# A change to a kernel

A Trainium2 kernel in raw Bass. Each change is traced through the code before it is run; then its result is given, and at the end why.

## The inputs

From the reference program:

~~~python
D_MODEL = 1024
BATCH = 1
SEQ = 256
DEPTH = 2
GRID_W = 64
CTX_LEN = 256
N_EVEN = (DEPTH + 1) // 2
N_ODD = DEPTH // 2
EPS = 1e-6
ROPE_HEAD_DIM = 64
ROPE_FREQS = ROPE_HEAD_DIM // 4
ROPE_BASE = 10000.0
SC_WIDTH = D_MODEL // 2
DA_HEADS = 4
DA_HEAD_DIM = ROPE_HEAD_DIM
DA_V_DIM = 2 * DA_HEAD_DIM
DA_QK_WIDTH = DA_HEADS * 2 * DA_HEAD_DIM
DA_WIDTH = DA_HEADS * DA_V_DIM
Q_BLOCK = 128
EVEN_SPLITS = (SC_WIDTH, 2 * SC_WIDTH, 3 * SC_WIDTH, 3 * SC_WIDTH + DA_QK_WIDTH, 3 * SC_WIDTH + 2 * DA_QK_WIDTH)
EVEN_IN = 3 * SC_WIDTH + 2 * DA_QK_WIDTH + DA_WIDTH
EVEN_OUT = SC_WIDTH + DA_WIDTH
POOL_WINDOWS = (2, 4, 8, 16)
POOL_RADII = tuple(w // 2 for w in POOL_WINDOWS)
POOL_GROUPS = 4
POOL_WIDTH = D_MODEL // 2
POOL_GROUP_DIM = POOL_WIDTH // POOL_GROUPS
RET_HEADS = 4
RET_QK_DIM = ROPE_HEAD_DIM
RET_V_DIM = 2 * RET_QK_DIM
RET_QK_WIDTH = RET_HEADS * RET_QK_DIM
RET_WIDTH = RET_HEADS * RET_V_DIM
RET_CHUNK = 128
ODD_OUT = POOL_WIDTH + RET_WIDTH
TOP_K = 4
def setup_inputs(seed=0):
    out = dict(first_inputs(seed))
    for name, value in second_inputs(seed + 1).items():
        if name != "x":
            out[name + "_2"] = value
    return out
def setup_inputs(seed=0):
    import zlib
    import numpy as np
    out = dict(_drawn_inputs(seed))
    spreads = {}
    factors = {'da_q_norm': 5.52,
     'da_k_norm': 4.811,
     'da_lq1': 7.666,
     'da_lk1': 8.0,
     'da_lq2': 6.449,
     'da_lk2': 8.0,
     'da_subln_g': 2.728,
     'pool_scale': 3.641,
     'ret_gn_g': 6.269,
     'ffn_conv_b': 8.0,
     'g_post_mix_2': 2.937,
     'attn_norm_w_2': 2.945,
     'hgrn_lb_2': 3.703,
     'hgrn_norm_w_2': 6.402,
     'g_post_ffn_2': 4.393,
     'b_router_2': 4.231,
     'b_gu_2': 8.0,
     'b_down_2': 8.0}
    for name, (base, spread) in spreads.items():
        noise = np.random.default_rng([zlib.crc32(name.encode()), seed]).standard_normal(out[name].shape)
        drawn = base * np.exp(spread * noise) if base else spread * noise
        out[name] = __import__('jax').numpy.asarray(drawn.astype(out[name].dtype))
    for name, factor in factors.items():
        out[name] = (out[name] * factor).astype(out[name].dtype)
    return out
~~~

## The kernel

This version passes the check below. Parts that the changes do not touch are left out, as marked.

~~~python
from contextlib import ExitStack
import numpy as np
import concourse.bass as bass
from concourse import mybir
ALU = mybir.AluOpType
ACT = mybir.ActivationFunctionType
AX = mybir.AxisListType
F32 = mybir.dt.float32
I32 = mybir.dt.int32
P = 128
D = 1024
DC = D // P
S = 256
T2 = 512
FFN = 2816
FC = FFN // P
# ... lines 17 to 21 left out
RING = 12
NARROW = 7
SLOT = 2048
GUC = 8
# ... lines 26 to 81 left out
def program(nc, xin, vec, tab, late, brouter, mod_w, ev_w_in, ev_w_out, od_w_in, od_w_out, pool_w,
            ffn_w_up, ffn_w_down, w_ada, w_in2, w_out2, w_router, w_gu, w_down, out):
    with ExitStack() as ctx:
        def sb(name, shape, dt=F32):
            return ctx.enter_context(nc.sbuf_tensor(name, shape, dt))
        def sem(name):
            return ctx.enter_context(nc.semaphore(name))
        wring = sb("wring", [P, RING, SLOT])
        xT = sb("xT", [P, DC, T2])
        hT = sb("hT", [P, DC, T2])
        big = sb("big", [P, 24, T2])
        tmp = sb("tmp", [P, 6, T2])
        vecs = sb("vecs", [P, NV])
        tabs = sb("tabs", [P, NT])
# ... lines 96 to 101 stand in the diff
        topi = sb("topi", [P, 8], mybir.dt.uint32)
        wr = sb("wr", [P, DC, NE])
        itab = rows.rearrange("p a b -> p (a b)")[:, 0:3 * (MAXB + 1)].bitcast(I32).rearrange("p (r b) -> p r b", r=3)
        bank = [ctx.enter_context(nc.psum_tensor(f"bank{i}", [P, 512], F32)) for i in range(8)]
        def V(name, a=0, b=None):
            at, n = VOFF[name]
            return vecs[:, at + a:at + (n if b is None else b)]
# ... lines 109 to 129 left out
        w_full = [sem(f"w_full{i}") for i in range(RING)]
        w_used = sem("w_used")
        names = {}
        def G(name):
            if name not in names:
                names[name] = sem(name)
            return names[name]
# ... lines 137 to 140 left out
        places = []
        ring_now = [range(RING)]
        ring_use = [[0, -1] for _ in range(RING)]
        handed_back = {}
        def place(pieces=1):
            i = min(ring_now[0], key=lambda i: ring_use[i][1])
            uses, last = ring_use[i]
# ... lines 148 to 150 left out
        def full(eng, key):
            b, n = turn[key]
            eng.wait_ge(bank_full[b], n + 1)
            return bank[b]
        def freed(eng, key):
            b, n = turn[key]
            eng.wait_ge(bank_free[b], n + 1)
# ... lines 158 to 160 left out
        def colsrc(w, c0, n=256, k0=0, k1=8):
            return (w[128 * k0:128 * k1, c0:c0 + n].rearrange("(k p) n -> p k n", p=P), (k1 - k0) * n)
        UNITS = [(h, qt) for h in range(4) for qt in range(4)]
        A2 = [(0, (0, 2, 4, 6)), (0, (1, 3, 5, 7)), (1, (0, 2)), (1, (1, 3)), (1, (4, 6)), (1, (5, 7))]
        NORM = [(0, 0, T2), (0, 3, T2), (1, 0, T2), (1, 3, S), (2, 0, S), (2, 3, S)]
# ... lines 166 to 237 left out
        NPAIR = FC
# ... lines 239 to 241 left out
        PART = [[wring[:, NARROW + 4, 768 * i + S * x:768 * i + S * x + S] for x in range(3)] for i in range(2)]
        COUT = [tmp[:, 4:6, :], big[:, 22:24, :]]
        DSUM = [wring[:, 4 + i, :].rearrange("p (k s) -> p k s", k=8) for i in range(3)]
        DPROD = {}
# ... lines 246 to 248 left out
        def down_banks(p):
            return [bank[(5 * p + x) % 8][:, 0:S] for x in range(5)]
        PRODUCTS = {}
        order = 0
        for i in range(NPAIR + 1):
            for name in ("first", "b22", "t2", "t1", "b21", "t3", "t4"):
                who = i - 1 if name == "b22" else i
                if 0 <= who < NPAIR:
                    order += 1
                    PRODUCTS[who, name] = order
# ... lines 259 to 270 stand in the diff
            def mm(o, l, r, start, stop, inc=None):
                ins = pe.matmul(o, l, r, start=start, stop=stop, skip_group_check=True)
                if inc is not None:
                    ins.then_inc(inc, 1)
                elif pending[0]:
                    ins.then_inc(w_used, 1)
                    pending[0] -= 1
                return ins
            def claim(key, b=None):
                if b is None:
                    b = ringbank[0] % 4
                    ringbank[0] += 1
                turn[key] = (b, turns[b])
                if turns[b]:
                    pe.wait_ge(bank_free[b], turns[b])
                turns[b] += 1
                return bank[b], bank_full[b]
            def slot(src):
                stream.append(src)
                i, uses = place(len(src) if isinstance(src, list) else 1)
                pe.wait_ge(w_full[i], 16 * (uses + 1))
                return wring[:, i, :]
            def done():
                pending[0] += 1
            def stat(key, mat, srcs, waits, b=None):
                bk, fl = claim(key, b)
                for i, s in enumerate(srcs):
                    waits(i)
                    last = i == len(srcs) - 1
                    mm(bk[:, 0:s.shape[-1]], mat, s, i == 0, last, fl if last else None)
# ... lines 301 to 307 stand in the diff
            def hwait(n, c):
                if DC * n + c + 1 > seen[0]:
                    seen[0] = DC * n + c + 1
                    pe.wait_ge(G("h_ready"), seen[0])
            def modulation(m, part):
                w = (mod_w[0], mod_w[1], w_ada[0])[m].rearrange("(p t) n -> p t n", t=8)
                bk, fl = claim(("mr", m, part), 7)
                for s in range(4):
                    ws = slot((w[:, 2 * s:2 * s + 2, D * part:D * part + D], 2048)).rearrange("p (k n) -> p k n", k=2)
                    for k in range(2):
                        t = 2 * s + k
                        for g in range(4):
# ... lines 320 to 328 stand in the diff
            def project(keys, src, n, T, wait=True, first=0, tok0=0):
                ws = slot(src).rearrange("p (k n) -> p k n", k=8)
                for cc, key in enumerate(keys):
                    bk, fl = claim(key)
                    for k in range(DC):
                        if wait:
                            hwait(n, k)
                        mm(bk[:, 0:T], ws[:, k, P * cc:P * cc + P], hT[:, k, tok0:tok0 + T],
                           k == 0, k == DC - 1, fl if k == DC - 1 else None)
                done()
            def project_rows(tag, w, c0, n, tiles, cols=range(2)):
                for s in cols:
                    ws = slot(colsrc(w, c0 + 256 * s)).rearrange("p (k n) -> p k n", k=8)
# ... lines 342 to 348 left out
            def contract(tag, w, srcs, T, waits, behind=None):
                ng = (len(srcs) + 7) // 8
                for pair in range(4):
                    b2 = [claim((tag, 2 * pair + cc)) for cc in range(2)]
                    for g in range(ng):
                        k0, k1 = 8 * g, min(8 * g + 8, len(srcs))
                        ws = slot(colsrc(w, 256 * pair, 256, k0, k1)).rearrange("p (k n) -> p k n", n=256)
                        for cc in range(2):
                            for k in range(k0, k1):
                                if pair == 0 and cc == 0:
                                    waits(k)
                                last = k == len(srcs) - 1
# ... lines 361 to 375 left out
            def ffn_seven():
# ... lines 377 to 389 left out
                def late():
                    last_product(NPAIR - 1)
                def last_product(i):
                    pe.wait_ge(G("st_c22"), i + 1)
                    product(i, "b22", pair_banks(i)[2], weights(own[i], 1, 1), hsum(3))
                    done()
                for i in range(NPAIR):
                    x0, x1, y0, y1 = pair_banks(i)
                    if i < 2:
# ... lines 399 to 404 stand in the diff
                        pe.wait_ge(G("st_out"), i - 1)
                        pe.wait_ge(G("st_c11"), i - 1)
# ... lines 407 to 421 left out
                    pe.wait_ge(G("st_u2"), i + 1)
                    if i == 0:
# ... lines 424 to 433 stand in the diff
                def group(p, g):
                    return [colsrc(w, 256 * p, 256, k0 + 4 * g, k0 + 4 * g + 4) for k0 in (0, 8)]
                def act(k0, th):
                    return [big[:, k0 + k, S * th:S * th + S] for k in range(8)]
                def run(p, name, o, mats, movs, start=False):
                    n = len(mats)
                    for k in range(n):
                        mm(o, mats[k], movs[k], start and k == 0, k == n - 1, G("dn_prod") if k == n - 1 else None)
                wsum = [WSUM[k // 4][:, :, k % 4, :] for k in range(8)]
                for p in range(4):
# ... lines 444 to 450 stand in the diff
                        return [wsum[k][:, t, :] for k in range(8)]
                    def direct(nh):
                        return [wd[:, k, P * nh:P * nh + P] for k in range(6)]
                    def kept(x):
                        return [DSUM[x][:, k, :] for k in range(8)]
                    if p == 0:
                        pe.wait_ge(G("st_out"), NPAIR - 1)
                        pe.wait_ge(G("st_c11"), NPAIR - 1)
# ... lines 459 to 470 stand in the diff
                    if p == 0:
                        pe.wait_ge(G("st_out"), NPAIR)
                        pe.wait_ge(G("st_c11"), NPAIR)
                    else:
# ... lines 475 to 492 stand in the diff
                pe.wait_ge(G("dn_c11"), 4)
# ... lines 494 to 496 left out
            modulation(0, 0)
            turn_rows(0, 0)
            modulation(0, 1)
            turn_rows(0, 1)
            bk, fl = claim("lam")
# ... lines 502 to 549 left out
            def fill(u, held):
                ws = held.rearrange("p (k n) -> p k n", k=8)
# ... lines 552 to 556 left out
                else:
                    part, j = FILL[u]
                    bk, fl = claim(("g", part, j))
                    for k in range(DC):
                        mm(bk[:, :], ws[:, k, P * (j % 2):P * (j % 2) + P], hT[:, k, :], k == 0, k == DC - 1,
                           fl if k == DC - 1 else None)
            for u in range(len(UNITS) + 2):
                if u < len(UNITS):
                    scores(u)
                    if u == 0:
                        held = slot(colsrc(win, 2560 + 256))
                    elif u >= 4 and u % 2 == 0:
                        part, j = FILL[u]
                        held = slot(colsrc(win, 512 * part + P * j))
# ... lines 571 to 597 stand in the diff
                freed(pe, key)
                bk, fl = claim(("rrot", i))
                mm(bk[:, 0:S], rotm, RK[i][:, 0:S] if i < 2 else RQ[i - 2], True, True, fl)
            def ret_scores(u):
# ... lines 602 to 604 left out
                bk, fl = claim(("ra", u), 4 + u % 2)
# ... lines 606 to 634 left out
            ws = slot((pool_w[0].rearrange("g c d -> c g d"), 512))
# ... lines 636 to 673 left out
            def a_pv(pair):
# ... lines 675 to 678 left out
                for i in range(len(hs)):
                    for kt in range(qt + 1):
                        for u, (bk, fl) in zip(pair, bks):
# ... lines 682 to 684 left out
                            last = i == len(hs) - 1 and kt == qt
# ... lines 686 to 807 left out
            def wslot(s, e):
                i, uses, last = places[base + s]
# ... lines 810 to 820 left out
            def gather(sels, inc):
                pe.wait_ge(G("m_sel"), sels)
                for tt in range(2):
                    for i in range(2):
                        last = tt == 1 and i == 1
# ... lines 826 to 835 left out
            def gate_up(ts, e, first=None):
                for t in ts:
                    ws = wslot(t, e)
# ... lines 839 to 847 left out
            def down(e):
                for s in range(4):
                    ws = wslot(GUC + s, e).rearrange("p (j n) -> p j n", j=2)
                    for j in range(2):
                        k = 2 * s + j
                        for i in range(2):
                            last = j == 1 and i == 1
# ... lines 855 to 916 left out
        def _(act):
            chain = [0]
            def link(ins):
                chain[0] += 1
                ins.then_inc(G("act_chain"), 1)
                act.wait_ge(G("act_chain"), chain[0])
            def A(o, i, f, **kw):
                return act.activation(o, i, f, **kw)
# ... lines 925 to 932 left out
            def norm_root(n, ready):
                m, part, T = NORM[n]
                if n in (0, 2, 4):
                    logs()
                for c in range(DC):
                    ready(c)
                    A(hT[:, c, 0:T], xT[:, c, 0:T], ACT.Square).then_inc(G("x_squared"), 1)
                rstd(("stat", n), tmp[:, 0, 0:T], D, T).then_inc(G("rstd"), 1)
            def norm_affine(n):
                m, part, T = NORM[n]
# ... lines 943 to 965 left out
            def ffn_seven():
                for i in range(NPAIR + 1):
                    if i < NPAIR:
                        act.wait_ge(G("st_prod"), PRODUCTS[i, "first"])
                        if i >= 2:
                            act.wait_ge(G("st_c22"), i - 1)
                        A(PART[i % 2][0], pair_banks(i)[0], ACT.Copy).then_inc(G("st_p1"), 1)
                    jj = (i - 1) // 2
                    if i % 2:
                        act.wait_ge(G("st_out"), i)
                        act.wait_ge(G("st_c11"), i)
                        for c in range(2):
                            j = 2 * jj + c
                            if j >= 4:
                                act.wait_ge(G("st_act"), j - 3)
                            A(tmp[:, j % 4, :], COUT[0][:, c, :], ACT.Identity, scale=V1("fcw_0", FC + j),
                              bias=V1("fcb_0", j)).then_inc(G("ffn_mid"), 1)
                    if i < NPAIR:
                        act.wait_ge(G("st_prod"), PRODUCTS[i, "b21"])
                        if i >= 2:
                            if i % 2:
                                act.wait_ge(G("st_act"), 2 * jj)
                            else:
                                act.wait_ge(G("st_conv"), i // 2)
                        A(COUT[i % 2][:, 0, 0:S], pair_banks(i)[0], ACT.Copy).then_inc(G("st_c11"), 1)
# ... lines 991 to 993 left out
                            A(tmp[:, j % 4, :], tmp[:, j % 4, :], ACT.Silu).then_inc(G("ffn_silu"), 1)
# ... lines 995 to 1010 stand in the diff
            act.wait_ge(G("vecs_in"), 16)
            act.wait_ge(G("cs_zero"), 1)
            A(cs[:, :, 0:2], V("cin").rearrange("p (t w) -> p t w", w=2), ACT.Silu)
            A(cs[:, :, 2], V("c2"), ACT.Silu).then_inc(G("cond"), 1)
# ... lines 1015 to 1017 left out
            take_rows(0, 0)
            take_rows(0, 1)
# ... lines 1020 to 1061 left out
            def copy_o(u):
                h, qt = UNITS[u]
                bk = full(act, ("o", u))
                release(A(Oh(h)[:, P * qt:P * qt + P], bk[:, 0:P], ACT.Copy), ("o", u))
            def copy_c(j):
                bk = full(act, ("g", 1, j))
                release(A(big[:, 20 + j, :], bk[:, :], ACT.Copy), ("g", 1, j))
            for u in range(len(UNITS) + 2):
                if u < len(UNITS):
                    exps(u)
                if u < 4:
# ... lines 1073 to 1080 stand in the diff
                    copy_o(u - 2)
            freed(act, ("o", len(UNITS) - 1))
            full(act, ("g", 0, 3))
            for h in range(4):
                A(hT[:, h, :], Oh(h), ACT.Square).then_inc(G("o_squared"), 1)
# ... lines 1086 to 1090 left out
            norm(2, lambda c: act.wait_ge(G("dn_res"), c + 1))
            act.dma_start(xT[:, 2:DC, S:T2], late.rearrange("p (k s) -> p k s", s=S)).then_inc(G("late_loaded"), 16)
            link(A(sm[:, 24:32], vecs[:, VOFF["decf"][0]:VOFF["decf"][0] + 8], ACT.Exp))
            link(A(sm[:, 24:32], sm[:, 24:32], ACT.Copy, scale=-1.0))
            def decay(h):
                if h:
                    act.wait_ge(G("rd_done"), h)
                else:
# ... lines 1099 to 1104 stand in the diff
                release(A(RK[i], bk[:, :], ACT.Copy), ("rk", i))
            decay(1)
            for i in range(2):
                bk = full(act, ("rq", i))
                release(A(RQ[i], bk[:, 0:S], ACT.Copy, scale=0.125), ("rq", i))
            decay(2)
            for s in range(2):
                for tt in range(4):
                    bk = full(act, ("v1", s, tt))
                    release(A(RV[tt][:, 256 * s:256 * s + 256], bk[:, 0:256], ACT.Copy), ("v1", s, tt))
# ... lines 1115 to 1234 left out
            rstd("post", tmp[:, 0, 0:S], D, S).then_inc(G("post_rstd"), 1)
# ... lines 1236 to 1255 left out
            def take_rows_x(n):
                act.wait_ge(G("m_rows"), n)
                A(XS, bank[7][:, :], ACT.Copy).then_inc(G("m_rows_out"), 1)
# ... lines 1259 to 1261 left out
            def take_act(n):
                act.wait_ge(G("m_at"), n)
                A(AC, bank[6][:, :], ACT.Copy).then_inc(G("m_ac"), 1)
            def take_g(n):
                act.wait_ge(G("m_gt"), n)
                A(SGT, bank[7][:, 0:S], ACT.Copy).then_inc(G("m_sgt"), 1)
# ... lines 1268 to 1281 left out
            for c in range(DC):
                A(hT[:, c, 0:S], bank[c // 2][:, S * (c % 2):S * (c % 2) + S], ACT.Square).then_inc(G("fin_sq"), 1)
# ... lines 1284 to 1287 left out
        def _(dve):
            chain = [0]
            v = dve
            def link(ins):
                chain[0] += 1
                ins.then_inc(G("dve_chain"), 1)
                dve.wait_ge(G("dve_chain"), chain[0])
            def TT(o, a, b, op):
                return v.tensor_tensor(o, a, b, op)
            def TS(o, a, s1, s2, op0, op1=None):
                return v.tensor_scalar(o, a, s1, s2, op0, op1) if op1 is not None else v.tensor_scalar(o, a, s1, None, op0)
            def STT(o, a, s1, b, op0, op1):
                return v.scalar_tensor_tensor(o, a, s1, b, op0, op1)
            MUL, ADD, SUB = ALU.mult, ALU.add, ALU.subtract
            def modulation(m, part):
                w = 2 if m < 2 else 1
                key = ("mod", m, part)
                bk = full(dve, key)
                mv = modv[:, m, 8 * part:8 * part + 8, :].rearrange("p (g i) w -> p g i w", i=2)
                bs = V(f"mod_b{m}", 8 * part, 8 * part + 8).rearrange("p (g i) -> p g i", i=2)
                tr = bk[:, 0:256].rearrange("p (i g w) -> p g i w", i=2, g=4)
                for x in range(w):
                    ins = TT(mv[:, :, :, x], tr[:, :, :, 2 if m == 2 else x], bs, ADD)
                release(ins, key)
                if part % 3 == 1:
                    freed(dve, key)
                    gain = (("n1_0", "n2_0"), ("n1_1", "n2_1"), ("gpm", "gpf"))[m][part // 3]
                    STT(gsc[:, 2 * m + part // 3, :, 0:w], modv[:, m, 8 * part:8 * part + 8, 0:w], 1.0,
                        V(gain).unsqueeze(2).to_broadcast([P, DC, w]), ADD, MUL).then_inc(G("gsc"), 1)
            def norm(n):
                T = NORM[n][2]
                dve.wait_ge(G("rstd"), n + 1)
                for c in range(DC):
                    TT(hT[:, c, 0:T], xT[:, c, 0:T], tmp[:, 0, 0:T], MUL).then_inc(G("x_scaled"), 1)
# ... lines 1322 to 1330 left out
            def ffn(l, T):
                for j in range(FC):
                    t = seg(tmp[:, j % 4, :], T)
                    bk = seg(full(dve, ("fa", l, j)), T)
                    dve.wait_ge(G("ffn_mid"), FC * l + j + 1)
# ... lines 1336 to 1338 left out
                    if j % 2:
                        for i in (j - 1, j):
                            bk = full(dve, ("fb", l, i))
                            dve.wait_ge(G("ffn_silu"), FC * l + i + 1)
# ... lines 1343 to 1346 left out
            def ffn_seven():
                def down_weight_sums(p, g):
                    at, uses, last = places[DPROD["slots", p] + g]
                    ws = wring[:, at, :].rearrange("p (h k n) -> p h k n", h=2, k=4)
                    b11, b12, b21, b22 = ws[:, 0, :, 0:P], ws[:, 0, :, P:], ws[:, 1, :, 0:P], ws[:, 1, :, P:]
# ... lines 1352 to 1355 left out
                    else:
                        dve.wait_ge(G("st_prod"), PRODUCTS[NPAIR - 2 + g, "t4"])
                    link(TT(t1, b12, b11, SUB))
                    link(TT(t2, b22, t1, SUB))
                    TT(t3, b22, b12, SUB)
# ... lines 1361 to 1366 stand in the diff
                    dve.wait_ge(G("st_act"), 2 * jj + 2)
                    link(TT(s1, a21, a22, ADD))
                    link(TT(s2, s1, a11, SUB))
                    TT(a21, a11, a21, SUB)
                    TT(s4, a12, s2, SUB).then_inc(G("dn_hsum"), 1)
# ... lines 1372 to 1399 stand in the diff
                def weight_sums(i):
                    at, uses, last = places[PAIR_SLOT[i]]
                    ws = wring[:, at, :].rearrange("p (k n) -> p k n", k=8)
                    b11, b12, b21, b22 = ws[:, 0:4, 0:P], ws[:, 0:4, P:], ws[:, 4:8, 0:P], ws[:, 4:8, P:]
                    t1, t2, t3, t4 = (WSUM[i % 2][:, t] for t in range(4))
                    dve.wait_ge(w_full[at], 16 * (uses + 1))
                    if i >= 2:
                        dve.wait_ge(G("st_prod"), PRODUCTS[i - 2, "t4"])
                    link(TT(t1, b12, b11, SUB))
                    link(TT(t2, b22, t1, SUB))
                    TT(t3, b22, b12, SUB)
                    TT(t4, t2, b21, SUB).then_inc(G("st_wsum"), 1)
                def hidden_sums():
# ... lines 1413 to 1417 left out
                    TT(HSUM[2], hT[:, 0:4, 0:S], hT[:, 0:4, S:T2], SUB).then_inc(G("st_hsum"), 1)
                    dve.wait_ge(G("st_hsum"), 1)
                    TT(HSUM[3], hT[:, 4:8, 0:S], HSUM[1], SUB).then_inc(G("st_hsum"), 1)
                def u2(i):
                    p1, q2, q3 = PART[i % 2]
                    dve.wait_ge(G("st_p1"), i + 1)
                    dve.wait_ge(G("st_prod"), PRODUCTS[i, "t2"])
                    TT(q2, pair_banks(i)[1], p1, ADD).then_inc(G("st_u2"), 1)
                def lower(i):
                    x0, x1, y0, y1 = pair_banks(i)
                    p1, q2, q3 = PART[i % 2]
                    dve.wait_ge(G("st_prod"), PRODUCTS[i, "t3"])
                    link(TT(q3, x1, p1, ADD))
                    TT(COUT[i % 2][:, 1, S:T2], y0, q3, ADD).then_inc(G("st_c22"), 1)
                    dve.wait_ge(G("st_prod"), PRODUCTS[i, "t4"])
                    TT(COUT[i % 2][:, 0, S:T2], q3, y1, SUB)
                def upper(i):
                    dve.wait_ge(G("st_prod"), PRODUCTS[i, "b22"])
                    TT(COUT[i % 2][:, 1, 0:S], pair_banks(i)[2], PART[i % 2][1], ADD).then_inc(G("st_out"), 1)
                def convolve(jj):
                    for c in range(2):
                        j = 2 * jj + c
                        t, co = seg(tmp[:, j % 4, :], T2), seg(COUT[0][:, c, :], T2)
# ... lines 1441 to 1444 left out
                def gate(jj):
                    dve.wait_ge(G("st_out"), 2 * jj + 2)
                    dve.wait_ge(G("st_c11"), 2 * jj + 2)
                    for c in range(2):
                        j = 2 * jj + c
                        dve.wait_ge(G("ffn_silu"), j + 1)
                        TT(big[:, j, :], tmp[:, j % 4, :], COUT[1][:, c, :], MUL).then_inc(G("st_act"), 1)
                dve.wait_ge(w_used, PAIR_SLOT["free"])
# ... lines 1453 to 1469 left out
                down_weight_sums(0, 1)
                upper(NPAIR - 1)
# ... lines 1472 to 1479 stand in the diff
            TT(sm[:, 32:36], V("hlb", 0, 4), V("hlb", 4, 8), SUB).then_inc(G("lb_diff"), 1)
            dve.wait_ge(G("tabs_in"), 16)
            norm(0)
            modulation(0, 0)
            modulation(0, 1)
            freed(dve, "lam")
            TS(sm[:, 4:5], sm[:, 2:3], sm[:, 3:4], LAM0, SUB, ADD).then_inc(G("lam"), 1)
            def qk_norm(c):
                dve.wait_ge(G("qk_rstd"), c + 1)
                STT(big[:, c, :], big[:, c, :], V("qg") if c < 4 else V("kg"), tmp[:, 2 + c % 2, :],
# ... lines 1490 to 1512 left out
            def att_p(u):
# ... lines 1514 to 1521 left out
                STT(e0, e0, sm[:, o + 4:o + 5], e1, MUL, SUB).then_inc(G("att_p"), 1)
            def conv_gates(part, j):
                cx, y = big[:, 20 + j, :], Yc(j)
                if part == 2:
# ... lines 1526 to 1532 left out
                    link(STT(yy[:, :, 0:S - 1], cc[:, :, 1:S], V1("scw", 8 + j), yy[:, :, 0:S - 1], MUL, ADD))
                elif part == 0:
# ... lines 1535 to 1537 left out
            for u in range(len(UNITS) + 1):
                if u < len(UNITS):
                    att_max(u)
                if u >= 1:
# ... lines 1542 to 1549 stand in the diff
                TS(Oh(h), Oh(h), 1.0 - LAM0, None, MUL).then_inc(G("o_normed"), 1)
            residual("wo0", 0, 2, T2)
            norm(1)
# ... lines 1553 to 1558 stand in the diff
                TS(MASKF[:, s_], C("rbase"), -128.0 * kt, 0.0, ADD, ALU.is_ge)
                TS(MASKB[:, s_], C("rbase"), -128.0 * kt, 0.0, ADD, ALU.is_le)
                link(TS(DISTB[:, s_], C("rbase"), -1.0, 128.0 * kt, MUL, ADD))
                TS(DISTB[:, s_], DISTB[:, s_], 0.0, None, ALU.max)
                c_ = slice(T2 + S * kt, T2 + S * kt + S)
                TS(DISTF[:, c_], C("rbase"), 256.0 - 128.0 * kt, None, ADD)
# ... lines 1565 to 1570 stand in the diff
                link(TT(EXPB[:, 0:T2], EXPB[:, 0:T2], MASKB, MUL))
                TT(RD[h], RD[h], EXPB, ADD).then_inc(G("rd_done"), 1)
# ... lines 1573 to 1788 left out
            def activate(n):
# ... lines 1790 to 1795 left out
                STT(LI, LI, 1.0, GL, ADD, MUL).then_inc(G("m_prod"), 1)
# ... lines 1797 to 1833 left out
        def _(sp):
            sp.dma_start(xT[:, :, :], xin).then_inc(G("x_loaded"), 16)
            n0 = MOE["slot0"]
            def load(n, src, w, at=0):
                i = places[n][0]
                sp.dma_start(wring[:, i, at:at + w] if len(src.shape) == 2 else
                             wring[:, i, at:at + w].rearrange("p (k n) -> p k n", k=src.shape[1]),
                             src).then_inc(w_full[i], 16)
            def wait_free(n):
                i, uses, last = places[n]
                if last >= 0:
                    sp.wait_ge(w_used, last + 1)
                if (last + 1, i) in handed_back:
                    if handed_back[last + 1, i]:
                        sp.wait_ge(G("st_prod"), PRODUCTS[NPAIR - 1, "b22"])
# ... lines 1849 to 1854 stand in the diff
                    for x, (piece, w) in enumerate(src):
# ... lines 1856 to 1861 stand in the diff
                return w_down[0, e, 256 * (s - GUC):256 * (s - GUC) + 256, :].rearrange("(j p) n -> p j n", p=P)
            for s in range(RING):
                wait_free(n0 + s)
                load(n0 + s, expert(s, 0), SLOT)
            sp.wait_ge(G("tables"), 1)
            with sp.Fori(1, NE) as e:
                c = sp.value_load(itab[0:1, 1, bass.ds(e - 1, 1)], min_val=0, max_val=MAXB - 2)
                for s in range(RING):
                    sp.wait_ge(G("moe_used"), c * RING + (s + 1))
# ... lines 1871 to 1874 left out
            for c in range(DC):
                sp.wait_ge(G("x_final"), c + 1)
                sp.dma_start(out[P * c:P * c + P, :], xT[:, c, 0:S]).then_inc(G("stored"), 16)
            sp.wait_ge(G("stored"), 16 * DC)
def columns(a):
    return np.asarray(a).reshape(-1, P).T
def kernel(**inputs):
# ... lines 1882 to 1914 left out
    args = [nc.dram_tensor("in_" + n, a.shape, mybir.dt.from_np(a.dtype), kind="ExternalInput").ap()
            for n, a in arrays.items()]
    args.append(nc.dram_tensor("out_x", (D, S), F32, kind="ExternalOutput").ap())
# ... lines 1918 to 1920 left out
~~~

## The check

Each version is built for the chip and then run in the instruction-level simulator with its race detector on. The run must end, and the outputs must be finite and agree with the reference within bounds. A version can fail by a data race, a semaphore race, a deadlock, NaN or inf, wrong values, a read of memory that it has not written, or a refusal by the build. The simulator fills memory that was never written with NaN and refuses most reads of bytes that still belong to an earlier tile. The race detector takes semaphore waits and drains, with what follows from them, as order. Queue order serves between TensorE's matmuls and transposes, except in the row-tile case below; on another engine it does not order a compute instruction's write after an earlier compute instruction's read, whatever the distance. It also counts as data races, when nothing orders them, two engines on one PSUM bank and 32-partition quadrant, reads included; two matmuls from different row tiles of one tiling mode into one bank and quadrant; and two Pool instructions in which different Q7 cores both read or both write the same 16 partitions, the cores being counted from each operand's start partition. A wait on an engine's compute instruction covers its earlier compute instructions. Most reads of SBUF or PSUM bytes last written under another tensor's name are refused, padding included.

## Change 1, to the kernel above

~~~diff
--- before.py
+++ after.py
@@ -96,6 +96,7 @@
         modv = sb("modv", [P, 3, 48, 2])
         gsc = sb("gsc", [P, 6, DC, 2])
         cs = sb("cs", [P, DC, 32])
+        sel = sb("sel", [P, 64])
         sm = sb("sm", [P, 128])
         brow = sb("brow", [1, NE])
         rows = sb("rows", [P, 2, 256])
@@ -259,12 +260,18 @@
         def pair_banks(i):
             return [bank[4 * (i % 2) + x][:, 0:S] for x in range(4)]
         PAIR_SLOT = {}
+        MODW = [wring[:, NARROW, 0:D], wring[:, NARROW, D:], hT[:, 6:8, :].rearrange("p a s -> p (a s)")]
+        sum0, sum1, sum2 = (t.rearrange("p a s -> p (a s)") for t in (tmp[:, 0:2, :], tmp[:, 2:4, :], big[:, 22:24, :]))
+        sum3 = wring[:, NARROW + 4, D:]
+        ACC = [(sum0, sum1), (sum2, sum3), (sum0,), (sum1,), (sum2,)]
+        summed = [0]
+        for part in range(5):
+            for t in range(8):
+                summed.append(summed[-1] + len(ACC[part]))
         MOE = {}
-        MOD_U = (3, 5, 9, 13, 15)
         FILL = {4 + 6 * pr + 2 * i + j: (part, 2 * pr + j) for pr in range(2) for i, part in enumerate((1, 2, 0))
                 for j in range(2)}
         IN_NORM = {1: (1, 5), 2: (2, 0), 3: (2, 3), 4: (2, 4)}
-        MOD_ORDER = [(m, part) for m in range(3) for part in range(6)]
         @block.tensor
         def _(pe):
             pending = [0]
@@ -301,7 +308,7 @@
             def norm(n):
                 T = NORM[n][2]
                 stat(("stat", n), ones, [hT[:, c, 0:T] for c in range(DC)],
-                     lambda c: pe.wait_ge(G("x_squared"), DC * n + c + 1), 4 if n == 2 else None)
+                     lambda c: pe.wait_ge(G("x_squared"), DC * n + c + 1), 5 if n == 2 else None)
                 if n in IN_NORM:
                     modulation(*IN_NORM[n])
             seen = [0]
@@ -320,9 +327,20 @@
                             mm(bk[32 * g:32 * g + 32, 0:256], cs[:, t, :], ws[:, k, 256 * g:256 * g + 256],
                                t == 0, t == 7, fl if t == 7 and g == 3 else None)
                     done()
-            def turn_rows(m, part):
+            def reduce(m, part, b):
+                ws = ACC[part]
+                if part == 0:
+                    pe.wait_ge(G("sel_set"), 1)
+                pe.wait_ge(G("mod_acc"), summed[8 * part + 8])
+                bk, fl = claim(("mr", m, part), b)
+                for x, acc in enumerate(ws):
+                    last = x == len(ws) - 1
+                    for g in range(4):
+                        mm(bk[32 * g:32 * g + 32, 0:256], sel[:, 32 - x:64 - x], acc[:, 256 * g:256 * g + 256],
+                           x == 0, last, fl if last and g == 3 else None)
+            def turn_rows(m, part, b=None):
                 freed(pe, ("mr", m, part))
-                bk, fl = claim(("mod", m, part), 6 if m == 0 else 7)
+                bk, fl = claim(("mod", m, part), b if b is not None else 6 if m == 0 else 7)
                 for i in range(2):
                     ins = pe.transpose(bk[:, P * i:P * i + P], rows[:, part % 2, P * i:P * i + P], ident)
                 ins.then_inc(fl, 1)
@@ -399,6 +417,9 @@
                         for b in range(4 * i, 4 * i + 4):
                             if turns[b]:
                                 pe.wait_ge(bank_free[b], turns[b])
+                    if i == 2:
+                        ring_now[0] = range(4)
+                        PAIR_SLOT["free_down"] = max(ring_use[x][1] for x in range(4, NARROW)) + 1
                     PAIR_SLOT[i] = len(stream)
                     own[i] = slot(colsrc(ffn_w_up[0], FFN * (i % 2) + 256 * (i // 2))).rearrange("p (k n) -> p k n", k=8)
                     if i >= 2:
@@ -424,10 +445,10 @@
                         pe.wait_ge(G("st_hsum"), 3)
                     product(i, "t3", x1, sums(i, 2), hsum(2))
                     product(i, "t4", y1, sums(i, 3), moving(1, 1), True)
-                ring_now[0] = (0, 1, 2, 3, NARROW, NARROW + 1)
-                for i in (NARROW, NARROW + 1):
-                    handed_back[len(places), i] = True
-                    ring_use[i][1] = len(places) - 1
+                ring_now[0] = (0, 1, 2, 3, NARROW + 1)
+                handed_back[len(places), NARROW + 1] = True
+                ring_use[NARROW + 1][1] = len(places) - 1
+                PAIR_SLOT["down"] = len(places)
                 down_seven(late)
             def down_seven(late):
                 w = ffn_w_down[0]
@@ -444,7 +465,6 @@
                     x0, x1, y0, y1, z = down_banks(p)
                     DPROD["slots", p] = len(stream)
                     wg = [slot(group(p, g)).rearrange("p (h k n) -> p h k n", h=2, k=4) for g in range(2)]
-                    wd = slot(colsrc(w, 256 * p, 256, 16, 22)).rearrange("p (k n) -> p k n", n=256)
                     def raw(h, nh):
                         return [wg[k // 4][:, h, k % 4, P * nh:P * nh + P] for k in range(8)]
                     def sums(t):
@@ -459,12 +479,18 @@
                         pe.wait_ge(G("st_act"), 16)
                     if p >= 2:
                         pe.wait_ge(G("dn_res"), 2 * (p - 1))
+                    if p == 3:
+                        freed(pe, ("mod", 1, 0))
                     run(p, "first", x0, raw(0, 0), act(0, 0), True)
                     if p == 0:
                         late()
                         pe.wait_ge(G("dn_hsum"), 4)
                     pe.wait_ge(G("dn_wsum"), 2 * p + 2)
                     run(p, "t2", x1, sums(1), kept(1), True)
+                    if p == 2:
+                        freed(pe, ("mod", 1, 5))
+                    if p == 3:
+                        freed(pe, ("mr", 1, 0))
                     run(p, "t1", y0, sums(0), kept(0), True)
                     pe.wait_ge(G("dn_u2"), p + 1)
                     run(p, "t3", x1, sums(2), act(0, 1))
@@ -475,18 +501,32 @@
                         pe.wait_ge(G("dn_c11"), p)
                     run(p, "t4", y1, sums(3), act(8, 1), True)
                     run(p, "b21", x0, raw(1, 0), act(8, 0))
+                    if p:
+                        pe.wait_ge(G("dn_res"), 2 * p)
+                    if p == 1:
+                        turn_rows(1, 5, 4)
+                    if p == 2:
+                        reduce(1, 0, 1)
+                    if p == 3:
+                        reduce(1, 1, 4)
+                        reduce(1, 2, 6)
+                    wd = slot(colsrc(w, 256 * p, 256, 16, 22)).rearrange("p (k n) -> p k n", n=256)
                     if p == 0:
                         pe.wait_ge(G("st_act"), FC)
                     run(p, "d11", x0, direct(0), [big[:, 16 + k, 0:S] for k in range(6)])
                     pe.wait_ge(G("dn_c22"), p + 1)
                     run(p, "b22", y0, raw(1, 1), kept(2))
                     run(p, "d12", y0, direct(1), [big[:, 16 + k, 0:S] for k in range(6)])
+                    if p == 2:
+                        turn_rows(1, 0, 7)
+                    if p == 3:
+                        turn_rows(1, 1, 5)
                     run(p, "d21", y1, direct(0), [big[:, 16 + k, S:T2] for k in range(6)])
                     run(p, "d22", z, direct(1), [big[:, 16 + k, S:T2] for k in range(6)], True)
                     for i in range(3):
                         done()
                 ring_now[0] = range(RING)
-                for i in (4, 5, 6, NARROW + 2, NARROW + 3, NARROW + 4):
+                for i in (4, 5, 6, NARROW, NARROW + 2, NARROW + 3, NARROW + 4):
                     handed_back[len(places), i] = False
                     ring_use[i][1] = len(places) - 1
                 pe.wait_ge(G("dn_res"), 6)
@@ -571,27 +611,27 @@
                     fill(u, held)
                     if u == 3 or (u >= 4 and u % 2):
                         done()
-                if u in MOD_U:
-                    modulation(1, MOD_U.index(u))
-                if u - 1 in MOD_U:
-                    turn_rows(1, MOD_U.index(u - 1))
                 if 1 <= u <= len(UNITS):
                     turn_p(u - 1)
                 if u >= 2:
                     pv(u - 2)
             for h in range(4):
                 stat(("os", h), ones, [hT[:, h, :]], lambda i: pe.wait_ge(G("o_squared"), h + 1))
-            ring_now[0] = range(4)
-            PAIR_SLOT["free"] = max(ring_use[i][1] for i in range(4, RING)) + 1
+            ring_now[0] = range(NARROW)
+            PAIR_SLOT["free"] = max(ring_use[i][1] for i in range(NARROW, RING)) + 1
             contract("wo0", ev_w_out[0], [Yc(j) for j in range(4)] + [Oh(h) for h in range(4)], T2,
                      lambda k: freed(pe, ("g", 0, k)) if k < 4 else pe.wait_ge(G("o_normed"), k - 3))
             ffn_seven()
-            turn_rows(*IN_NORM[1])
+            turn_rows(1, 2, 4)
             norm(2)
+            reduce(1, 3, 6)
+            reduce(1, 4, 4)
             win = od_w_in[0]
             project([("rk", 0), ("rk", 1)], colsrc(win, 768), 2, T2)
             turn_rows(*IN_NORM[2])
+            turn_rows(1, 3, 6)
             project([("rq", 0), ("rq", 1)], colsrc(win, 512), 2, S)
+            turn_rows(1, 4, 7)
             project_rows("v1", win, 1024, 2, range(4))
             for i in range(4):
                 key = ("rk", i) if i < 2 else ("rq", i - 2)
@@ -995,16 +1035,18 @@
             def down_seven():
                 for p in range(4):
                     act.wait_ge(G("dn_prod"), DPROD[p, "first"])
-                    if p == 1:
-                        act.wait_ge(G("st_out"), NPAIR)
+                    if p:
+                        act.wait_ge(G("dn_c22"), p)
+                    A(PART[0][0], down_banks(p)[0], ACT.Copy).then_inc(G("dn_p1"), 1)
                     if p >= 2:
-                        act.wait_ge(G("dn_c22"), p - 1)
-                    A(PART[p % 2][0], down_banks(p)[0], ACT.Copy).then_inc(G("dn_p1"), 1)
+                        take_rows(1, p - 2)
+                take_rows(1, 2)
+            in_rows = {}
             def take_rows(m, part):
                 bk = full(act, ("mr", m, part))
-                i = MOD_ORDER.index((m, part))
-                if i >= 2:
-                    full(act, ("mod", *MOD_ORDER[i - 2]))
+                if part % 2 in in_rows:
+                    full(act, in_rows[part % 2])
+                in_rows[part % 2] = ("mod", m, part)
                 release(A(rows[:, part % 2, :], bk[:, 0:256], ACT.Copy), ("mr", m, part))
             act.dma_start(vecs[:, :], vec).then_inc(G("vecs_in"), 16)
             act.dma_start(tabs[:, :], tab).then_inc(G("tabs_in"), 16)
@@ -1073,8 +1115,6 @@
                     take_v(1, u)
                 if u in FILL and FILL[u][0] == 1:
                     copy_c(FILL[u][1])
-                if u in MOD_U:
-                    take_rows(1, MOD_U.index(u))
                 if 1 <= u <= len(UNITS):
                     copy_pt(u - 1)
                 if u >= 2:
@@ -1099,6 +1139,8 @@
                     act.wait_ge(G("dist"), 1)
                 A(RD[h], DISTF, ACT.Exp, scale=sm[:, 24 + h:25 + h])
                 A(EXPB, DISTB, ACT.Exp, scale=sm[:, 28 + h:29 + h]).then_inc(G("decays"), 1)
+            take_rows(1, 3)
+            take_rows(1, 4)
             decay(0)
             for i in range(2):
                 bk = full(act, ("rk", i))
@@ -1361,6 +1403,8 @@
                     TT(t4, b21, t2, SUB).then_inc(G("dn_wsum"), 1)
                 def down_hidden_sums(jj):
                     k = 2 * jj - 8
+                    if k == 0:
+                        dve.wait_ge(w_used, PAIR_SLOT["free_down"])
                     a11, a21 = big[:, k:k + 2, 0:S], big[:, k:k + 2, S:T2]
                     a12, a22 = big[:, k + 8:k + 10, 0:S], big[:, k + 8:k + 10, S:T2]
                     s1, s2, s4 = (DSUM[x][:, k:k + 2, :] for x in range(3))
@@ -1372,28 +1416,53 @@
                 def add_to_x(c, hf, src):
                     return STT(xT[:, c, S * hf:S * hf + S], src, modv[:, 0, 40 + c, hf:hf + 1],
                                xT[:, c, S * hf:S * hf + S], MUL, ADD)
+                steps = iter([(part, t, x) for part in range(5) for t in range(8) for x in range(len(ACC[part]))])
+                def accumulate(count):
+                    for i in range(count):
+                        part, t, x = next(steps)
+                        n, acc = 8 * part + t, ACC[part][x]
+                        if x == 0:
+                            dve.wait_ge(G(f"modw_in{n % 3}"), 16 * (n // 3 + 1))
+                        if t == 0 and x == 0 and part >= 2:
+                            full(dve, ("mr", 1, 0 if part < 4 else 1))
+                        if t:
+                            dve.wait_ge(G("mod_acc"), summed[n - 1] + x + 1)
+                            ins = STT(acc, MODW[n % 3], cs[:, t, x:x + 1], acc, MUL, ADD)
+                        else:
+                            ins = TS(acc, MODW[n % 3], cs[:, t, x:x + 1], None, MUL)
+                        ins.then_inc(G("mod_acc"), 1)
                 def down_results(p):
                     x0, x1, y0, y1, z = down_banks(p)
-                    p1, q2, q3 = PART[p % 2]
-                    co = COUT[p % 2]
+                    p1, q2, q3 = PART[0]
+                    co = COUT[0]
                     c21, c12, c22 = co[:, 0, S:T2], co[:, 1, 0:S], co[:, 1, S:T2]
+                    if p == 0:
+                        dve.wait_ge(G("st_act"), FC)
+                    accumulate(4 if p else 2)
                     dve.wait_ge(G("dn_p1"), p + 1)
                     dve.wait_ge(G("dn_prod"), DPROD[p, "t2"])
                     TT(q2, x1, p1, ADD).then_inc(G("dn_u2"), 1)
+                    accumulate(4)
                     dve.wait_ge(G("dn_prod"), DPROD[p, "t3"])
                     link(TT(q3, x1, p1, ADD))
                     TT(c22, y0, q3, ADD).then_inc(G("dn_c22"), 1)
+                    accumulate(2 if p < 3 else 4)
                     if p < 3:
                         down_weight_sums(p + 1, 0)
                         down_weight_sums(p + 1, 1)
                     dve.wait_ge(G("dn_prod"), DPROD[p, "d11"])
                     add_to_x(2 * p, 0, x0).then_inc(G("dn_c11"), 1)
+                    accumulate(4)
                     dve.wait_ge(G("dn_prod"), DPROD[p, "d12"])
                     link(TT(c12, y0, q2, ADD))
                     add_to_x(2 * p + 1, 0, c12)
+                    if p == 1:
+                        modulation(1, 5)
                     dve.wait_ge(G("dn_prod"), DPROD[p, "d21"])
                     link(TT(c21, y1, q3, ADD))
                     add_to_x(2 * p, 1, c21).then_inc(G("dn_res"), 1)
+                    if p >= 2:
+                        modulation(1, p - 2)
                     dve.wait_ge(G("dn_prod"), DPROD[p, "d22"])
                     link(TT(c22, z, c22, ADD))
                     add_to_x(2 * p + 1, 1, c22).then_inc(G("dn_res"), 1)
@@ -1472,8 +1541,10 @@
                 gate(NPAIR // 2 - 1)
                 for p in range(4):
                     down_results(p)
-                modulation(*IN_NORM[1])
+                modulation(1, 2)
             v.memset(cs[:, :, :], 0.0).then_inc(G("cs_zero"), 1)
+            link(v.memset(sel[:, :], 0.0))
+            v.memset(sel[:, 32:33], 1.0).then_inc(G("sel_set"), 1)
             dve.wait_ge(G("vecs_in"), 16)
             TT(sm[0:64, 0:1], V("lq1")[0:64], V("lk1")[0:64], MUL)
             TT(sm[0:64, 1:2], V("lq2")[0:64], V("lk2")[0:64], MUL).then_inc(G("lam_prod"), 1)
@@ -1542,8 +1613,6 @@
                     att_p(u - 1)
                 if u - 1 in FILL:
                     conv_gates(*FILL[u - 1])
-                if u - 1 in MOD_U:
-                    modulation(1, MOD_U.index(u - 1))
             for h in range(4):
                 dve.wait_ge(G("o_rstd"), h + 1)
                 link(STT(Oh(h), Oh(h), V("subln"), tmp[:, h, :], MUL, MUL))
@@ -1553,6 +1622,8 @@
             ffn_seven()
             norm(2)
             dve.wait_ge(G("x_scaled"), 3 * DC)
+            full(dve, ("mr", 1, 3))
+            full(dve, ("mr", 1, 4))
             for kt in range(2):
                 s_ = slice(S * kt, S * kt + S)
                 TS(DISTF[:, s_], C("rbase"), -128.0 * kt, 0.0, ADD, ALU.max)
@@ -1565,6 +1636,8 @@
                 ins = TS(DISTB[:, c_], C("rbase"), -1.0, 256.0 + 128.0 * kt, MUL, ADD)
             ins.then_inc(G("dist"), 1)
             modulation(*IN_NORM[2])
+            modulation(1, 3)
+            modulation(1, 4)
             for h in range(4):
                 dve.wait_ge(G("decays"), h + 1)
                 TT(RD[h][:, 0:T2], RD[h][:, 0:T2], MASKF, MUL)
@@ -1849,6 +1922,16 @@
                     else:
                         sp.wait_ge(G("dn_prod"), DPROD[3, "d22"])
                         sp.wait_ge(G("dn_res"), DC)
+                        full(sp, ("mr", 1, 4))
+            def load_mod(n):
+                part, t = n // 8, n % 8
+                if n == 0:
+                    sp.wait_ge(G("st_prod"), PRODUCTS[NPAIR - 1, "b22"])
+                if n >= 3:
+                    sp.wait_ge(G("mod_acc"), summed[n - 2])
+                w = mod_w[1].rearrange("(p t) n -> p t n", t=8)
+                sp.dma_start(MODW[n % 3], w[:, t, D * part:D * part + D]).then_inc(G(f"modw_in{n % 3}"), 16)
+            beside = {4: range(0, 7), 7: range(7, 15), 10: range(15, 28), 13: range(28, 40)}
             for n, src in enumerate(stream):
                 wait_free(n)
                 if isinstance(src, list):
@@ -1856,6 +1939,8 @@
                         load(n, piece, w, w * x)
                 else:
                     load(n, *src)
+                for k in beside.get(n - PAIR_SLOT["down"], ()):
+                    load_mod(k)
             def expert(s, e):
                 if s < GUC:
                     return w_gu[0, e, P * s:P * s + P, :]
~~~

### Trace

1. Hunks in order.
 - New `sel` [P,64].
 - `MODW` (wring slot 7 in two halves, hT[:,6:8]); `ACC` (sum0=tmp[0:2], sum1=tmp[2:4], sum2=big[22:24], sum3=slot 11 columns 1024:2048); `summed`. `MOD_U` and `MOD_ORDER` go.
 - PE: norm(2) stat moves to bank 5; new `reduce`; `turn_rows` gets a bank; ring is range(4) from pair 2; slot 7 is no longer handed to the down ring; `wd` is placed late; reduces and transposes enter `down_seven`; the modulations in attention go; wo0 uses ring range(7).
 - ACT: PART[0] only; `take_rows` inside `down_seven`; `in_rows` by parity; takes of (1,3),(1,4) before decay.
 - DVE: `free_down` wait, `accumulate`, COUT[0]/PART[0] only, modulations (1,0) to (1,4) moved, `sel` memsets.
 - SP: `load_mod`, `beside`, and an extra wait on ("mr",1,4).

2. Mathematics. The loads use `w[:, t, D * part:D * part + D]` from "(p t) n", as `modulation` does. `reduce` uses `sel[:, 32 - x:64 - x]`: with only column 32 set, x=0 puts the sum in row 0 and x=1 in row 1 of each 32-row group. All 32 rows get written, so the transpose reads no old rows. Parts 2 to 4 have no x=1 sum: row 1 becomes 0 and modv column 1 becomes bias only. Is that column used? NORM gives (1,3,S), so after part 1 the odd layer runs over S tokens; the remaining uses are left out, but the value is finite.

3. Counts. `summed` ends parts at 16, 32, 40, 48, 56. Accumulate calls are 2+4+2+4=12, 14, 14, and 4+4+4+4=16: total 56, so `next(steps)` does not run out. A step with t>0 waits `summed[n - 1] + x + 1`, exactly the previous write of that accumulator.

4. Buffer reuse in loads. n=3 waits summed[1]=2 (both steps of n=0); n=27 waits summed[25]=41; n=39 waits summed[37]=54. Each is the last read of buffer n%3. n=0 waits for the last b22, the final entry of PRODUCTS, covering PE reads of hT and of slot 7. The old code released slot 7 on that same event.

5. Streaming order, a deadlock suspect. Down entries per p are wg, wg, wd, so 0..11; 12..15 are modulation(2,0). The ring (0,1,2,3,8) gives reuse distance 5: entry 5 has last 0, entry 10 last 5, entry 13 last 8. The handed slots carry last 11, so 12 and 13 choose ordinary slots (last 7 and 8).
 - p=0: entries 3 and 4 need pair 21's done, which `late()` supplies and t2 posts. Loads 0..6 follow; load 6 needs 8 accumulations, inside p=0's 12.
 - p=1: the first accumulate uses n=6,7. Load 7 follows entry 7, whose w_used comes from p=0's three dones, posted by "first" of p=1. That run waits for no DVE step of p=1.
 - p=2: n=15 and 16 follow entry 10 (last 5), posted by "first" of p=2.
 - p=3: n=28 follows entry 13 (last 8), posted by "first" of p=3. Entry 11 follows load 27, which needs 41, met after the first step of p=3.
 Each SP wait is met by earlier work.

6. Does the overwriting of an accumulator cycle with PE? n=16 (step 32, second accumulate of p=2) needs `full(dve, ("mr", 1, 0))`. PE reaches `reduce(1, 0, 1)` after t3, t4 and b21; t3 needs dn_u2=3, incremented before that accumulate, and dn_c22 is awaited only after d11. n=32 in p=3 needs mr(1,1), likewise after b21 and with dn_res>=6 from p=2. No cycle on the printed lines.

7. Banks. p uses banks 0-4; 5,6,7,0,1; 2-6; 7,0,1,2,3.
 - Bank 4 for (1,5) at p=1: z of p=0, read by dn_res 2. The next raw use is y0 of p=2, behind `freed(pe, ("mod", 1, 5))`.
 - Bank 1 at p=2: z of p=1, covered by dn_res>=4; the next use is y0 of p=3, behind freed mr(1,0).
 - Bank 7 at p=2: y0 of p=1, same wait; x0 of p=3 waits freed mod(1,0).
 - Banks 4, 6, 5 at p=3: y0, z, y1 of p=2, covered by dn_res>=6.
 - The stat claims bank 5 after mod(1,1) is freed, earlier in DVE order than dn_res 8.

8. DVE hazards from single PART and COUT. c22 of p+1 overwrites bytes read by the last `add_to_x` of p. Queue order does not serve. In p=1 the first accumulate issues steps 12 to 15; n=7 waits mod_acc>=13, step 12's completion, covering every earlier DVE instruction. p=2 waits 27, p=3 waits 41. q2, q3, c21 and c12 are covered too. ACT's write of PART[0][0] waits dn_c22>=p, after q3 read p1. For p=0, `st_act` FC covers the gates, COUT[1] and tmp, and by engine order the last upper and lower on PART.

9. Accumulator storage against later users. sum3 overlaps PART[1], which is dead after pair 21. ACT's norm(2) writes tmp[:,0]: `take_rows(1, 2)` precedes it on ACT, so sum0's last PE read is done. ACT squares hT chunks 6 and 7 after dn_res 7 and 8, later than all 56 steps. For DISTF and its neighbours, DVE waits mr(1,3) and mr(1,4); ACT's takes precede decay. Slots 7 and 11 return to SP behind dn_res 8 and full mr(1,4). The DSUM slots wait `free_down`, recorded after pairs 0 and 1 were placed.

10. Row staging. Parity order on ACT: (1,5); (1,0); (1,1); (1,2); (2,0), whose take is in left-out lines, presumably in norm(2); (1,3); (1,4). Could (1,4) waiting for mod(2,0) block? PE issues turn_rows(2,0) after project rk, which needs h_ready and the SP loads. SP's extra wait needs reduce(1,4), issued before that project and fed by entries up to 15. Entries 14 and 15 need p=3's dones, posted by the first stat matmuls. Then (1,3) and (1,4) are turned, and ACT's decay comes later. It closes.

11. gsc order remains (0,1),(0,4),(1,1),(1,4) before any printed later one; (1,1) is modulated in p=3, ahead of dn_res 8. cs as a [P,1] scalar and the [128,32] `sel` weights are legal; each quadrant's first matmul has start. `sel` is linked between memsets and awaited through sel_set. SBUF growth is 256 bytes per partition.

12. No fault found. Riskiest is the reuse of hT[:,6:8] and slot 7 while SP interleaves loads; `summed[n - 2]`, the b22 wait and dn_res close it. Residual risk lies in left-out aliases (WSUM, HSUM, EXPB, RD), unseen take_rows sites and unused-column assumptions. The forecast is a pass.

Verdict before the run: it passes the check (chance of passing: 80 in 100).

### Result

The version passed the check. It also gave the right result on a Trainium2 chip.

## Why change 1 passed

A near version failed with a data race:

~~~text
RaceCondition: Single-core race (core 0)
WRITE(big) without proper synchronization with prior op READ(big) which is PE instruction #1700, but this WRITE is only synchronized with PE instructions through #1661.
Prior Instruction I-2277 :  PE Matmult out=[dt.float32@bank4_set+32768:[[512, 32], [1, 256]]] in=[dt.float32@big_set+11776:[[12288, 128], [1, 256]], dt.float32@sel_set+32:[[64, 128], [1, 32]]] start_tensor_calc=True stop_tensor_calc=True tile_size=(128, 32) tile_position=(0, 64) 
[cut]
~~~

From that version to this one:

~~~diff
--- before.py
+++ after.py
@@ -1623,4 +1623,6 @@
             norm(2)
             dve.wait_ge(G("x_scaled"), 3 * DC)
+            full(dve, ("mr", 1, 3))
+            full(dve, ("mr", 1, 4))
             for kt in range(2):
                 s_ = slice(S * kt, S * kt + S)
~~~

The tightest place is `sum2`, that is `big[:, 22:24, :]`. `ACC[4]` is `(sum2,)`, and PE reads it in `reduce(1, 4, 4)`, issued after `norm(2)`. DVE then writes its distance and mask tables. What DVE had waited on before, `rstd` and `x_scaled`, follows only from the statistics matmuls, which precede the reduces. The two added lines `full(dve, ("mr", 1, 3))` and `full(dve, ("mr", 1, 4))` hold DVE until the last matmul of each reduce.

The near version lacks exactly these lines. Its reader outputs to bank 4 from `big_set+11776`, which is row 23 column 0, with start and stop both true and tile position (0, 64). That fits `reduce(1, 4, 4)`, g = 2; `reduce(1, 1, 4)` has two terms. The count agrees if each number is one matmul: 1661 as the last statistic, 32 modulation matmuls, four of `reduce(1, 3, 6)`, then the third of `reduce(1, 4, 4)` is 1700. The message does not name the writer; it is likely a DVE `TS` of the table block, whose aliases are left out.

The rule comes from the check and the message: a write needs a wait that covers the earlier read on another engine. The Trainium skill agrees that the engines run in parallel and synchronize only through semaphores.

The trace in hindsight. The forecast was right. Step 9 decided it: "DVE waits mr(1,3) and mr(1,4)" is the protection that the near version lacks, though step 12 ranked hT and slot 7 as riskier.

Step 4 is false in "n=39 waits summed[37]=54": `summed[32]` is 48 and parts 4's terms add one each, so it is 53. The buffer order still holds, since 53 covers n = 36.

The accumulate total of 56, the bank lists and the waits 13, 27 and 41 recount correctly. Step 10 guessed the take of (2,0) ("presumably in norm(2)"). Step 2 left the unused columns open, and step 12 the left-out aliases; the passing runs, on the simulator and the chip, settle these for the tested inputs.

To carry over. When a change makes one engine read scratch later than before, check each later writer of the bytes under their aliases for a wait that covers that very read; a wait on an earlier result of the same engine, here the norm's statistic, does not cover it.
